# A change to a kernel

A Trainium2 kernel in raw Bass. Each change is traced through the code before it is run; then its result is given, and at the end why.

## The inputs

From the reference program:

~~~python
D_MODEL = 1024
BATCH = 1
SEQ = 512
DEPTH = 2
CHUNK = 64
NORM_EPS = 1e-6
FFN_HALF = 0.5
D_FF = 2816
A_HEAD_DIM = 64
A_WIDTH = D_MODEL // 2
A_HEADS = A_WIDTH // A_HEAD_DIM
W_LORA = 64
A_LORA = 64
G_LORA = 128
GN_EPS = 64e-5
A_PROJ = 3 * A_WIDTH + W_LORA + A_LORA + G_LORA
A_SPLITS = (A_WIDTH, 2 * A_WIDTH, 3 * A_WIDTH, 3 * A_WIDTH + W_LORA,
            3 * A_WIDTH + W_LORA + A_LORA)
B_WIDTH = D_MODEL // 2
B_BLOCKS = 8
B_BLOCK_DIM = B_WIDTH // B_BLOCKS
CONV_WIDTH = 4
LRU_C = 8.0
IN_PROJ = A_PROJ + 2 * B_WIDTH
C_HEAD_DIM = 64
C_HEADS = D_MODEL // C_HEAD_DIM
C_WIDTH = C_HEADS * C_HEAD_DIM
Q_BLOCK = 128
HEAD_DIM = 64
A_GROUPS = 4
A_WIDTH_2 = A_GROUPS * HEAD_DIM
A_CHUNK = 128
B_HEADS = 4
B_WIDTH_2 = B_HEADS * HEAD_DIM
RET_CHUNK = 128
ROPE_BASE = 10000.0
C_HEADS_2 = 8
C_KV_HEADS = 2
C_WIDTH_2 = C_HEADS_2 * HEAD_DIM
C_KV_WIDTH = C_KV_HEADS * HEAD_DIM
CMP_BLOCK = 32
CMP_STRIDE = 16
SEL_BLOCK = 64
N_SEL = 8
WINDOW = 512
CONV_WIDTH_2 = 3
def setup_inputs(seed=0):
    out = dict(first_inputs(seed))
    for name, value in second_inputs(seed + 1).items():
        if name != "x":
            out[name + "_2"] = value
    return out
def setup_inputs(seed=0):
    import zlib
    import numpy as np
    out = dict(_drawn_inputs(seed))
    spreads = {}
    factors = {'l0_k_k': 3.532, 'l0_gate_a_b': 8.0, 'l0_gate_x_b': 8.0}
    for name, (base, spread) in spreads.items():
        noise = np.random.default_rng([zlib.crc32(name.encode()), seed]).standard_normal(out[name].shape)
        drawn = base * np.exp(spread * noise) if base else spread * noise
        out[name] = __import__('jax').numpy.asarray(drawn.astype(out[name].dtype))
    for name, factor in factors.items():
        out[name] = (out[name] * factor).astype(out[name].dtype)
    return out
~~~

## The kernel

This version passes the check below. Parts that the changes do not touch are left out, as marked.

~~~python
import numpy as np
import concourse.bass as bass
from concourse import mybir
from contextlib import ExitStack
F32 = mybir.dt.float32
F32R = mybir.dt.float32r
ALU = mybir.AluOpType
ACT = mybir.ActivationFunctionType
AX = mybir.AxisListType.X
T = 512
D = 1024
DFF = 2816
NF = 22
CH = 8
NRAW = 4
NSPL = 4
# ... lines 17 to 31 left out
    at, out = 0, {}
# ... lines 33 to 36 left out
PC, NPC = param_columns()
# ... lines 38 to 86 left out
    at, where, arr = 0, {}, []
# ... lines 88 to 103 left out
    def did(self, *events):
        self.count += 1
        for event in events:
            self.table[event] = (self.handle.name, self.count)
        return self.handle
class Waits:
    def __init__(self, engine, handles, table):
        self.engine, self.handles, self.table, self.passed = engine, handles, table, {}
    def wait_ge(self, *events):
        for event in events:
            if not self.table:
                continue
            name, count = self.table[event]
            if self.passed.get(name, 0) < count:
                self.passed[name] = count
                self.engine.wait_ge(self.handles[name], count)
class Ring:
    def __init__(self, buffers):
        self.buffers, self.ended, self.held = buffers, [()] * len(buffers), set()
        self.all, self.at, self.where, self.former = tuple(range(len(buffers))), {}, {}, {}
    def plan(self, name, *ended, hold=False, group=None):
        group = group or self.all
        at = self.at.get(group, 0)
# ... lines 127 to 129 left out
        self.at[group] = at + 1
# ... lines 131 to 140 left out
PREP_AT = {7: [(0, 0)], 9: [(0, 1)], 10: [(0, 2)], 11: [(0, 3), (1, 0)], 12: [(1, 1)], 13: [(1, 2)],
           14: [(1, 3), (2, 0)], 15: [(2, 1)], 16: [(2, 2)], 17: [(2, 3), (3, 0)], 18: [(3, 1)], 19: [(3, 2)],
# ... lines 143 to 159 stand in the diff
    if not early:
        for m in range(8):
            for k in range(kt):
                yield m, k, k == 0, k == kt - 1
        return
    rest = [k for k in range(kt) if k not in early]
    for ks in (early, rest):
        for m in range(4):
            for k in ks:
                yield m, k, k == early[0], k == rest[-1]
    for m in range(4, 8):
        for k in range(kt):
            yield m, k, k == 0, k == kt - 1
# ... lines 173 to 192 left out
def build(nc, a, order, known):
    ctx = ExitStack()
    with ctx:
# ... lines 196 to 203 left out
        def place(name, cols, dt=F32, at=None):
            if at is None:
                at = cur[0]
                cur[0] += -(-cols * 4 // 32) * 32
            return nc.alloc_sbuf_tensor_at(name, [128, cols], dt, offset=at), at
        X, _ = place("X", 8 * T)
        RAW, _ = place("RAW", NRAW * CH * 128)
        SPH, _ = place("SPH", NSPL * CH * 128, F32R)
        SPL, _ = place("SPL", NSPL * CH * 128, F32R)
        HH, h_at = place("HH", 8 * T, F32R)
        HL, _ = place("HL", 8 * T, F32R)
        Yh, _ = place("Yh", 8 * T, at=h_at)
        AH, a_at = place("AH", NF * T, F32R)
        AL, _ = place("AL", NF * T, F32R)
        WK, _ = place("WK", 2 * NF * T, at=a_at)
        SCR, _ = place("SCR", 5 * T)
        ACC, _ = place("ACC", T)
        RS, _ = place("RS", T)
        ADA, _ = place("ADA", 1024)
        PCT, _ = place("PCT", NPC)
        CST, _ = place("CST", 3 * 128)
        MOD, _ = place("MOD", 96)
        SML, _ = place("SML", 48)
        LNM, _ = place("LNM", 48)
# ... lines 228 to 233 stand in the diff
        pe_done, act_done = signal("s_tensor_done"), signal("s_scalar_done")
        dve_done, pool_done = signal("s_vector_done"), signal("s_gpsimd_done")
# ... lines 236 to 251 left out
        def pc(name, i=0, n=1):
            return PCT[:, PC[name] + i:PC[name] + i + n]
        def xt(k):
            return X[:, k * T:(k + 1) * T]
        def wk(u, n=1):
            return WK[:, u * T:(u + n) * T]
# ... lines 258 to 272 left out
        rwkv = {"RM": ACC[:], "LW": [wk(26 + j) for j in range(4)], "R0": wk(26), "SA": wk(27), "KT": wk(28),
                "BT": wk(29), "MID": small[:, 0:16], "DD": small[:, 16:32], "DM": small[:, 32:48],
                "DE": small[:, 48:64], "S": small[:, 64:320], "LV": WK[:, 38 * T:38 * T + 480], "Y": [wk(12), RS[:]],
                "MX": {}, "KQ": [wk(36), SCR[:, 2 * T:3 * T]]}
        for hf in range(2):
            for i, name in enumerate(("MT", "RB", "RK")):
# ... lines 279 to 282 left out
               "TT": [(YLa if c < 2 else YLb)[:, c % 2 * 2 * T:(c % 2 + 1) * 2 * T] for c in range(4)]}
        def b8(m, n=8):
# ... lines 285 to 291 stand in the diff
                 "AT": [[wk(36 + 2 * i + h) for h in range(2)] for i in range(4)], "CONST": wk(24),
                 "IR": AL[:, 3 * T:3 * T + 128], "CA": AL[:, 3 * T + 128:3 * T + 256]}
# ... lines 294 to 296 left out
        def hyb_places(s):
# ... lines 298 to 302 left out
            H.update(C1=C1, PERM=C1[:, 0:128], CAUS=C1[:, 128:256], COS=C1[:, 256:768], SIN=C1[:, 768:1280],
# ... lines 304 to 312 left out
                     PTC=[RS[:], ACC[:]], PP=[WK[:, w1 + 2560 * i:w1 + 2560 * i + 2560] for i in range(2)],
# ... lines 314 to 316 left out
        def ahead_of(s, i):
            return BASE[s] + max(8, i + AHEAD)
# ... lines 319 to 323 left out
        def out_of(s):
            return Yh if s in NAMES or s in (CONV0, CONV1) else Y0 if s == MIX0 else Y1 if s == MIX1 else Ya
# ... lines 326 to 343 left out
        def plan_out(s, first_chunk, kt, ended):
            for n, (m, k, first, last) in enumerate(out_order(kt, EARLY_OUT.get(s))):
# ... lines 346 to 377 left out
        def plan_mix0():
# ... lines 379 to 390 left out
            plan_first(s, "proj", ended)
            ps.plan(("xsum", s), ("xln", s))
            for i in range(22):
                if i >= 6:
                    ps.plan(("proj", s, i), ended(i))
                    plan_chunk(BASE[s] + i)
                if i < 14:
                    scr.plan(("pc0", i), ("pw0", i), group=(0, 1))
                if i in BONUS_SUMS_AT:
                    ps.plan(("bonmm", BONUS_SUMS_AT[i]), ("bon", BONUS_SUMS_AT[i]))
                for j, q in PREP_AT.get(i, ()):
                    prep(j, q)
            def lru(j, part):
                if part == 1:
                    ps.plan(("ga", j), ("gta", j))
                    ps.plan(("gx", j), ("gtx", j))
                elif part == 2:
                    scr.plan(("gq", j), ("gm2", j), group=(4,))
            def inverse(p, i):
# ... lines 410 to 422 left out
            def chunk(c, i):
                if i < 3:
                    for hf in range(2):
                        nm = ("MT", "RB", "RK")[i]
                        ps.plan((nm, c, hf), (nm + "m", c, hf))
                elif i == 3:
                    ps.plan(("ktp", c), ("kt", c))
                    ps.plan(("btp", c), ("bt", c))
                elif i == 4:
                    for hf in range(2):
                        ps.plan(("r0p", c, hf), ("r0", c, hf))
                elif i == 5:
                    ps.plan(("sap", c), ("sa_", c))
                else:
                    ps.plan(("yp", c), ("yc", c))
                    ps.plan(("sp", c), ("sadd", c) if c < 3 else ("yc", c))
# ... lines 439 to 448 left out
            for i in range(STEPS_INV):
# ... lines 450 to 455 stand in the diff
            for what, c, i in recurrence_steps():
                if what == "inverse":
# ... lines 458 to 463 stand in the diff
        def plan_mix1():
            s = MIX1
            plan_first(s, "proj", lambda i: ("qk", i))
            ps.plan(("xsum", s), ("xln", s))
            for i in range(6, 16):
                ps.plan(("proj", s, i), ("qk", i))
# ... lines 470 to 496 left out
        def plan_conv(s):
            plan_first(s, "proj", lambda i: ("c2", s, i))
            for i in range(6, 2 * NF):
                ps.plan(("proj", s, i), ("c2", s, i))
# ... lines 501 to 505 left out
        def plan_hyb(s):
# ... lines 507 to 512 left out
            def pieces(at):
                for what, *x in HYB_PIECES.get(at, ()):
# ... lines 515 to 587 left out
        def tensor_program(e):
# ... lines 589 to 616 left out
            def project_first(s, wname, cols):
                for k in range(8):
# ... lines 619 to 621 left out
                    for i in range(6):
                        if k == 0:
                            w.wait_ge(*ps.before("proj", s, i))
# ... lines 625 to 629 left out
                    for i, (wh, used) in enumerate(halves):
                        mm = e.matmul(ps["proj", s, i][:], wh, hl, start=False, stop=k == 7)
                        if used or k == 7:
                            mm.then_inc(pe_done.did(*used, *([("proj", s, i)] if k == 7 else [])))
            def project(s, i, wname, c0):
                w.wait_ge(*ps.before("proj", s, i))
# ... lines 636 to 655 left out
            def project_out(s, wname, kt, pairs, ready):
                for m, k, first, last in out_order(kt, EARLY_OUT.get(s)):
# ... lines 658 to 671 left out
            def mean_and_squares(s):
                y7 = out_of(s)[:, 7 * T:8 * T]
                for name, acc, ready, last, made in (("ysum", ACC, ("yacc", s, 6), y7, ("yc", s, 7)),
                                                     ("yvar", RS, ("ysqs", s, 6), scr["yq", s, 7], ("ysq", s, 7))):
# ... lines 676 to 690 left out
            def conv(s):
# ... lines 692 to 698 left out
            def mix0(s):
                cols = [128 * m for m in MIX0_TILES]
                R, K, V, LO, GLO = [0, 1, 2, 3], [4, 5, 6, 7], [8, 9, 10, 11], 12, 13
                sm = wk(41, 3)
                def prep(j, q):
# ... lines 704 to 709 left out
                    elif q == 1:
                        w.wait_ge(("kq", j), *ps.before("kqmm", j))
                        e.matmul(ps["kqmm", j][:], BD, rwkv["KQ"][j % 2], start=True, stop=True).then_inc(
# ... lines 713 to 715 left out
                for i in range(6, 22):
                    project(s, i, "l0_w_in", cols[i])
                    if i in BONUS_SUMS_AT:
                        j = BONUS_SUMS_AT[i]
                        w.wait_ge(("rk_", j), *ps.before("bonmm", j))
                        e.matmul(ps["bonmm", j][:], BD, rwkv["KQ"][j % 2], start=True, stop=True).then_inc(
                            pe_done.did(("bonmm", j)))
                    for j, q in PREP_AT.get(i, ()):
# ... lines 724 to 730 stand in the diff
                            for h in (0, 64):
                                mm = e.matmul(ps[name, j][h:h + 64, :], sm[h:h + 64, o + 64 * j:o + 64 * j + 64],
                                              xc[h:h + 64, :], start=True, stop=True)
                            mm.then_inc(pe_done.did((name, j)))
                AA, KK = [14, 15, 16, 17], [18, 19, 20, 21]
                S, R0, SA, KT_, BT_ = rwkv["S"], rwkv["R0"], rwkv["SA"], rwkv["KT"], rwkv["BT"]
                MX = rwkv["MX"]
                def products(name, c, lt, rt):
                    cs = slice(128 * c, 128 * c + 128)
                    w.wait_ge(("prep_dd",), *ps.before(name, c, 0), *ps.before(name, c, 1))
# ... lines 741 to 747 left out
                def inverse(p, i):
# ... lines 749 to 815 left out
                def chunk(c, i):
# ... lines 817 to 851 left out
                    else:
                        w.wait_ge(("sa_", c), ("kt", c), ("bt", c), ("RBm", c, 1), ("RKm", c, 1))
                        w.wait_ge(*ps.before("yp", c), *ps.before("sp", c))
# ... lines 855 to 868 left out
                        for part, j in [(0, j) for j in range(4)] + [(part, j) for j in range(4) for part in (1, 2)]:
                            for hf in range(2):
# ... lines 871 to 874 left out
                                o = ps["yp", c][p0:p0 + 64, 128 * j:128 * j + 128]
# ... lines 876 to 884 left out
                        mm.then_inc(pe_done.did(("yp", c)))
# ... lines 886 to 899 left out
                        mm.then_inc(pe_done.did(("fg", c)))
                for i in range(STEPS_INV):
# ... lines 902 to 907 stand in the diff
                            for j in range(4):
                                mm = e.transpose(ps["vtp", c][:, 128 * j:128 * j + 128],
                                                 wk(V[j])[:, 128 * c:128 * c + 128], IDENT)
                            mm.then_inc(pe_done.did(("vtp", c)))
                for what, c, i in recurrence_steps():
                    if what == "inverse":
# ... lines 914 to 919 stand in the diff
                sum_rows(s, ("yacc", s, 6), scr["yq", s, 7], ("ysq", s, 7))
# ... lines 921 to 992 left out
            def hyb(s):
# ... lines 994 to 997 left out
                KB, QB, QC = [4, 5], [2, 3], [8, 9, 10, 11]
# ... lines 999 to 1166 left out
        def scalar_program(e):
            w = Waits(e, handles, known)
            halved = [0]
            def halve_to(c):
                while halved[0] <= min(c, a["chunks"] - 1):
                    n = halved[0]
                    w.wait_ge(("raw", item_of(n)), *([("used", n - NSPL)] if n >= NSPL else []))
                    q, r = n % NSPL * 1024, item_of(n) % NRAW * 1024
                    e.activation(SPH[:, q:q + 1024], RAW[:, r:r + 1024], ACT.Copy).then_inc(hi_ready.did(("hi", n)))
                    halved[0] += 1
            def ln_exp_table():
                e.preload_act_table_set("natural_log_exp_and_others")
            def rsqrt_of(src, out, eps, scale, first, second, load=True):
                if load:
                    ln_exp_table()
                e.activation(out, src, ACT.Ln, bias=eps, scale=scale).then_inc(act_done.did(first))
                w.wait_ge(first)
                e.activation(out, out, ACT.Exp, scale=-0.5).then_inc(act_done.did(second))
            def rsqrt_of_x(s, *free):
                w.wait_ge(("xsum", s), *free)
                rsqrt_of(ps["xsum", s][:], RS[:], EPS6, 1.0, ("xln", s), ("rs", s), s == 0)
            def squares_of_out(s):
                for m in range(8):
                    halve_to(ahead_of_out(s, m))
                    if m == 7:
                        ln_exp_table()
                    if m == 0:
                        w.wait_ge(("out", s, 0), ("xsum", s), *([("rcolp",)] if s == MIX1 else []))
                        e.activation(ACC[:], ps["out", s, 0][:], ACT.Square).then_inc(act_done.did(("ysq", s, 0)))
                    else:
                        w.wait_ge(("out", s, m), *scr.before("yq", s, m))
                        e.activation(scr["yq", s, m], ps["out", s, m][:], ACT.Square).then_inc(
                            act_done.did(("ysq", s, m)))
            def rsqrt_of_y(s, *free):
                w.wait_ge(("ysum", s), *free)
                rsqrt_of(ps["ysum", s][:], RS[:], EPS6, 1.0, ("yln", s), ("yrs", s), False)
            def next_tile(s, k, free):
# ... lines 1204 to 1206 left out
                if s in GAINS:
                    w.wait_ge(("x", s, k), free)
                    e.activation(hi, xt(k), ACT.Copy, scale=pc(GAINS[s], k)).then_inc(act_done.did(("hh", s, k)))
                    if k == 0:
                        w.wait_ge(*([("ysum", s - 1)] if s else []))
                        e.activation(ACC[:], xt(0), ACT.Square).then_inc(act_done.did(("xsq", s, 0)))
                    else:
                        w.wait_ge(*scr.before("xq", s, k))
                        e.activation(scr["xq", s, k], xt(k), ACT.Square).then_inc(act_done.did(("xsq", s, k)))
# ... lines 1216 to 1218 left out
            def next_tiles(s):
                for k in range(8):
                    next_tile(s, k, ("out", s - 1, 7))
                    if k % 2:
                        halve_to(BASE[s] + 3 + k // 2)
            def ffn(s):
                if s == 0:
                    halve_to(BASE[s] + 6)
                rsqrt_of_x(s, *rs_free(s))
                for m in range(NF):
                    halve_to(ahead_of(s, 2 * m + 1))
# ... lines 1230 to 1236 left out
            def mix0(s):
                om = SCRX
                s1, s2 = om[:, 16:20], om[:, 20:24]
                XB, GB = [30, 31, 32, 33], [34, 35, 36, 37]
                K, V, LO, GLO, AA, KK = [4, 5, 6, 7], [8, 9, 10, 11], 12, 13, [14, 15, 16, 17], [18, 19, 20, 21]
                LW, MX, KQ = rwkv["LW"], rwkv["MX"], rwkv["KQ"]
                rsqrt_of_x(s, *rs_free(s))
                w.wait_ge(("lam_min",))
# ... lines 1245 to 1250 stand in the diff
                        e.activation(LW[j], ps["sz", j][:], ACT.Tanh, scale=0.5, bias=pc("l0_w0", j)).then_inc(
                            act_done.did(("lw_t", j)))
# ... lines 1253 to 1261 stand in the diff
                        e.activation(LW[j], LW[j], ACT.Identity, scale=DECAY, bias=DECAY).then_inc(
                            act_done.did(("lw1", j)))
                    elif q == 1:
                        w.wait_ge(("kqmax", j))
                        ln_exp_table()
                        e.activation(KQ[j % 2], KQ[j % 2], ACT.Ln).then_inc(act_done.did(("kqln", j)))
                        w.wait_ge(("kqln", j))
                        e.activation(KQ[j % 2], KQ[j % 2], ACT.Exp, scale=-0.5).then_inc(
# ... lines 1270 to 1275 stand in the diff
                                     bias=om[:, 24 + j:25 + j]).then_inc(act_done.did(("kmul", j)))
                        w.wait_ge(("cwm", j), *scr.before("ex", j))
                        e.activation(scr["ex", j], scr["cw", j], ACT.Exp).then_inc(act_done.did(("ex", j)))
                        w.wait_ge(("lw2", j), ("de", j))
# ... lines 1280 to 1286 stand in the diff
                        e.activation(wk(m), scr["pc0", i], ACT.Copy, scale=om[:, m:m + 1]).then_inc(
                            act_done.did(("pa0", i)))
                    if i == 1:
                        w.wait_ge(("pw0", 0))
                        e.activation(wk(LO)[0:64, :], wk(LO)[0:64, :], ACT.Tanh).then_inc(act_done.did(("lo_tanh",)))
                    elif i == 14:
                        w.wait_ge(("pw0", 13))
                        e.activation(wk(GLO), wk(GLO), ACT.Tanh, scale=0.5).then_inc(act_done.did(("glo_t",)))
                    for j, q in PREP_AT.get(i, ()):
                        prep(j, q)
                w.wait_ge(("de", 3))
# ... lines 1298 to 1315 stand in the diff
                        e.activation(L["M2"], ps["gx", j][:], ACT.Tanh, scale=0.5, bias=pc("l0_gate_x_b", j)).then_inc(
                            act_done.did(("gtx", j)))
                    elif part == 2:
                        w.wait_ge(("lam8",), ("iu", j), ("gta", j))
                        e.activation(L["M2"], L["A"], ACT.Tanh, scale=s2[:, j:j + 1], bias=s2[:, j:j + 1]).then_inc(
                            act_done.did(("gt2", j)))
                        e.activation(L["A"], L["A"], ACT.Exp, scale=s1[:, j:j + 1], bias=s1[:, j:j + 1]).then_inc(
                            act_done.did(("a_", j)))
                        w.wait_ge(("a_", j), *scr.before("gq", j))
                        e.activation(scr["gq", j], L["A"], ACT.Square).then_inc(act_done.did(("a2", j)))
                    elif part == 3:
# ... lines 1327 to 1333 stand in the diff
                    if i == 1:
                        for hf in range(2):
                            w.wait_ge(("w0", p, hf), ("prep_dd",), *([("nm", 1, 4)] if p else []))
# ... lines 1337 to 1354 left out
                            e.activation(inv["T64"][c % 2][64:128, :], ps["nm", c, 6][64:128, :], ACT.Copy).then_inc(
                                act_done.did(("nmc", c, 6)))
# ... lines 1357 to 1363 stand in the diff
                            w.wait_ge(("r0p", c, hf))
                            e.activation(rwkv["R0"][:, 256 * hf:256 * hf + 256], ps["r0p", c, hf][:, 0:256],
                                         ACT.Copy).then_inc(act_done.did(("r0", c, hf)))
                    elif i == 5:
# ... lines 1368 to 1374 stand in the diff
                    y = rwkv["Y"][c % 2]
                    if i == 1:
                        w.wait_ge(("fy", c), *scr.before("fq", c))
                        e.activation(scr["fq", c], y, ACT.Square).then_inc(act_done.did(("fq", c)))
# ... lines 1379 to 1384 left out
                                     ACT.Copy).then_inc(act_done.did(("yhi", c)))
                for i in range(STEPS_INV):
# ... lines 1387 to 1392 stand in the diff
                            e.activation(wk(V[c]), ps["vtp", c][:], ACT.Copy).then_inc(act_done.did(("vt", c)))
                for what, c, i in recurrence_steps():
                    if what == "inverse":
# ... lines 1396 to 1401 stand in the diff
                rsqrt_of_y(s, ("pe0", 21), ("ml", 7))
                next_tiles(s + 1)
            def mix1(s):
                rsqrt_of_x(s, *rs_free(s))
                rcol = SCRX[:, 0:4]
                for i in range(6, 16):
                    halve_to(ahead_of(s, i - 4))
# ... lines 1409 to 1415 left out
                halve_to(ahead_of(s, 15))
# ... lines 1417 to 1437 left out
                for half in range(2):
                    halve_to(BASE[s] + 16 + 4 * half + 2 + AHEAD)
                    for c in range(4):
                        w.wait_ge(("vp", s, half, c), ("rcol",), *ah_free(s))
                        e.activation(wk(16 + 2 * c, 2)[:, 512 * half:512 * half + 512], ps["vp", s, half, c][:], ACT.Copy,
                                     scale=rcol[:, c:c + 1]).then_inc(act_done.did(("v", half, c)))
                halve_to(BASE[s] + 23 + AHEAD)
# ... lines 1445 to 1455 left out
            def scaled_out(s, l, o, *free):
                Y = out_of(s)
                def square(k):
                    w.wait_ge(("yc", s, k), *(scr.before("yq", s, k) if k else rs_free(s)))
                    e.activation(scr["yq", s, k] if k else RS[:], Y[:, k * T:(k + 1) * T], ACT.Square).then_inc(
                        act_done.did(("ysq", s, k)))
                for m in range(8):
                    halve_to(ahead_of_out(s, m))
# ... lines 1464 to 1466 left out
                    e.activation(Y[:, m * T:(m + 1) * T], ps["out", s, m][:], ACT.Copy, scale=modc(l, o, m)).then_inc(
# ... lines 1468 to 1473 left out
            def layer_norm(s, gname, bname):
                Y = out_of(s)
                w.wait_ge(("ysum", s), *scr.before("d2", s))
                e.activation(scr["d2", s], ps["ysum", s][:], ACT.Square).then_inc(act_done.did(("d2", s)))
# ... lines 1478 to 1490 left out
            def conv(s):
                l = (s - CONV0) // 2
                cwn, cbn = f"conv_w_2{l}", f"conv_b_2{l}"
                for m in range(NF):
                    halve_to(ahead_of(s, 2 * m + 1))
                    for i, mt, nm in ((2 * m, m, "g"), (2 * m + 1, NF + m, "u")):
                        g = scr[nm, s, m]
                        w.wait_ge(("proj", s, i), *scr.before(nm, s, m))
# ... lines 1499 to 1507 left out
            def hyb(s):
                l = (s - HYB0) // 2
                H = hyb_places(s)
                U, QB, GB, QC = [0, 1], [2, 3], [6, 7], [8, 9, 10, 11]
                def tile(i):
                    m = HYB_TILES[i]
                    if m in U or m in GB or m in QC:
                        f, sc = (ACT.Gelu_apprx_tanh, 1.0) if m in U else (ACT.Silu, 1.0) if m in GB else (ACT.Copy, 0.125)
                        w.wait_ge(("proj", s, i), *ah_free(s))
                        e.activation(wk(m), ps["proj", s, i][:], f, scale=sc).then_inc(act_done.did(("pj", s, m)))
                def pieces(at):
                    for what, *x in HYB_PIECES.get(at, ()):
# ... lines 1520 to 1524 left out
                        elif what == "sgmean":
                            for hf in range(2):
                                q = scr["sgq", s, hf].rearrange("p (c g d) -> p c g d", c=2, g=4)
                                w.wait_ge(("sgc", s), *scr.before("sgq", s, hf))
                                e.activation(q, H["VA"][:, 2 * hf:2 * hf + 2], ACT.Square).then_inc(
                                    act_done.did(("sgsq", s, hf)))
                        elif what == "rety":
# ... lines 1532 to 1534 left out
                            if j == 0:
                                ln_exp_table()
                                w.wait_ge(("sgr", s, 1))
                                e.activation(H["VV"], H["VV"], ACT.Ln, bias=EPS5, scale=1.0 / 64).then_inc(
                                    act_done.did(("sgln", s)))
                                w.wait_ge(("sgln", s))
                                e.activation(H["VV"], H["VV"], ACT.Exp, scale=-0.5).then_inc(act_done.did(("sgrs", s)))
                        elif what == "gmean":
                            j = x[0]
                            w.wait_ge(("gy", s, j), *scr.before("gq", s, j))
                            e.activation(scr["gq", s, j], wk(QB[j]), ACT.Square).then_inc(act_done.did(("gq", s, j)))
# ... lines 1546 to 1600 left out
                e.activation(H["GT"].rearrange("p (c x) -> p c x", c=4), gsrc, ACT.Tanh, scale=0.5).then_inc(
                    act_done.did(("gtt", s)))
                scores(0, 2)
                for m in range(8):
# ... lines 1605 to 1614 left out
                    if 1 <= m <= 4:
                        k = m - 1
                        w.wait_ge(("vp", s, 1, 3), ("sgo", s, k) if k < 2 else ("gnl0", s, k - 2))
                        e.activation(hp(k)[0], wk((U + QB)[k]), ACT.Copy).then_inc(act_done.did(("out_hi", s, k)))
# ... lines 1619 to 1634 left out
        def vector_program(e):
# ... lines 1636 to 1657 left out
            def halve_to(c):
                while halved[0] <= min(c, a["chunks"] - 1):
                    n = halved[0]
                    if n % 2 == 0 and 0 < n <= 2 * N_ADA:
                        ada(n // 2 - 1)
                    if n == 2 * N_ADA + 2:
                        mods(N_ADA // 8 - 1)
                    w.wait_ge(("hi", n))
                    q, r = n % NSPL * 1024, item_of(n) % NRAW * 1024
                    e.tensor_tensor(SPL[:, q:q + 1024], RAW[:, r:r + 1024], SPH[:, q:q + 1024].bitcast(F32),
                                    ALU.subtract).then_inc(lo_ready.did(("lo", n)))
                    halved[0] += 1
# ... lines 1670 to 1706 left out
            def postnorm(s, gname):
                Y = out_of(s)
                def scale(k):
                    y = Y[:, k * T:(k + 1) * T]
                    w.wait_ge(("yrs", s), ("y", s, k))
                    e.tensor_tensor(y, y, RS[:], ALU.mult).then_inc(dve_done.did(("ysc", s, k)))
# ... lines 1713 to 1725 left out
            def ffn(s):
                for m in range(NF):
                    halve_to(ahead_of(s, 2 * m + 1))
                    g, u = scr["g", s, m], scr["u", s, m]
                    w.wait_ge(("proj", s, 2 * m), ("rs", s), *scr.before("g", s, m))
                    e.tensor_tensor(g, ps["proj", s, 2 * m][:], RS[:], ALU.mult).then_inc(
                        dve_done.did(("gate", s, m)))
                    w.wait_ge(("proj", s, 2 * m + 1), *scr.before("u", s, m))
                    e.tensor_tensor(u, ps["proj", s, 2 * m + 1][:], RS[:], ALU.mult).then_inc(
# ... lines 1735 to 1741 left out
            def mix0(s):
# ... lines 1743 to 1745 left out
                R, K, V, LO, GLO = [0, 1, 2, 3], [4, 5, 6, 7], [8, 9, 10, 11], 12, 13
                AA, KK, BON = [14, 15, 16, 17], [18, 19, 20, 21], [22, 23, 24, 25]
                XB, GB = [30, 31, 32, 33], [34, 35, 36, 37]
                LW, RM = rwkv["LW"], rwkv["RM"]
# ... lines 1750 to 1760 left out
                h.then_inc(dve_done.did(("halved_b",)))
                def mix(i):
                    m = MIX0_TILES[i]
                    w.wait_ge(("pa0", i))
                    e.scalar_tensor_tensor(wk(m)[:, 1:T], scr["pc0", i][:, 0:T - 1], pc("l0_mu", m), wk(m)[:, 1:T],
                                           ALU.mult, ALU.add).then_inc(dve_done.did(("pw0", i)))
                def bonus(j):
                    w.wait_ge(("bonmm", j), ("pw0", 9 + j))
                    e.tensor_tensor(wk(BON[j]), ps["bonmm", j][:], wk(V[j]), ALU.mult).then_inc(
                        dve_done.did(("bon", j)))
                def prep(j, q):
                    if q == 0:
                        return
                    kq, cw = rwkv["KQ"][j % 2], scr["cw", j]
                    if q == 1:
# ... lines 1776 to 1779 left out
                        e.tensor_scalar(kq, ps["kqmm", j][:], 1e-24, None, ALU.max).then_inc(
# ... lines 1781 to 1790 left out
                    elif q == 2:
                        w.wait_ge(("kqrs", j), ("kk0", j))
                        e.tensor_tensor(wk(KK[j]), wk(KK[j]), kq, ALU.mult).then_inc(dve_done.did(("kk1", j)))
                        w.wait_ge(("kmul", j))
                        e.tensor_tensor(wk(K[j]), wk(K[j]), kq, ALU.mult).then_inc(dve_done.did(("k1", j)))
                        w.wait_ge(("k1", j), ("pw0", 5 + j))
                        e.scalar_tensor_tensor(kq, wk(R[j]), pc("l0_r_k", j), wk(K[j]), ALU.mult, ALU.mult).then_inc(
# ... lines 1798 to 1800 left out
                    else:
# ... lines 1802 to 1807 left out
                        w.wait_ge(("enx", j))
                        e.tensor_tensor(wk(K[j]), wk(K[j]), cw, ALU.mult).then_inc(dve_done.did(("kcw", j)))
# ... lines 1810 to 1816 stand in the diff
                        e.tensor_tensor(scr["pc0", i], ps["proj", s, i][:], RS[:], ALU.mult).then_inc(
                            dve_done.did(("pe0", i)))
                    else:
                        e.tensor_tensor(wk((XB + GB)[i - 14]), ps["proj", s, i][:], RS[:], ALU.mult).then_inc(
                            dve_done.did(("pe0", i)))
# ... lines 1822 to 1835 left out
                    for j, q in PREP_AT.get(i, ()):
                        prep(j, q)
# ... lines 1838 to 1844 stand in the diff
                        for d in (1, 2, 3):
                            done = ("conv", j) if d == 3 else ("conv", j, d)
                            w.wait_ge(former)
                            e.scalar_tensor_tensor(xc[:, d:T], x[:, 0:T - d], pc("l0_conv_w", 4 * (3 - d) + j),
                                                   xc[:, d:T], ALU.mult, ALU.add).then_inc(dve_done.did(done))
                            former = done
                    elif part == 1:
                        w.wait_ge(("gtx", j), ("conv", j))
                        e.scalar_tensor_tensor(L["U"], L["M2"], 1.0, L["U"], ALU.add, ALU.mult).then_inc(
                            dve_done.did(("iu", j)))
                    elif part == 2:
                        w.wait_ge(("a2", j))
                        e.scalar_tensor_tensor(L["M2"], scr["gq", j], 1.0, L["M2"], ALU.add, ALU.mult).then_inc(
                            dve_done.did(("gm2", j)))
                    elif part == 3:
                        w.wait_ge(("sqrt", j), ("iu", j))
                        e.scalar_tensor_tensor(L["M2"], L["U"], 0.5, L["M2"], ALU.mult, ALU.mult).then_inc(
                            dve_done.did(("u_", j)))
                        w.wait_ge(("u_", j))
                        e.tensor_tensor_scan(L["U"], L["A"], L["M2"], 0.0, ALU.mult, ALU.add).then_inc(
                            dve_done.did(("h_", j)))
                        w.wait_ge(("gelu", j), ("h_", j))
                        e.tensor_tensor(wk(GB[j]), wk(GB[j]), L["U"], ALU.mult).then_inc(dve_done.did(("yb", j)))
                    else:
                        hi, lo = hp(4 + j)
                        w.wait_ge(("mh", 4 + j))
                        e.tensor_tensor(lo, wk(GB[j]), hi.bitcast(F32), ALU.subtract).then_inc(
                            dve_done.did(("ml", 4 + j)))
                S, MX, LV = rwkv["S"], rwkv["MX"], rwkv["LV"]
# ... lines 1874 to 1880 left out
                def inverse(p, i):
                    lv, pair = i // 2, (2 * p, 2 * p + 1)
                    if i == 0:
                        for c in pair:
                            for hf in range(2):
                                w.wait_ge(("lt", c), ("lv",), ("proj", s, 21))
# ... lines 1887 to 1932 left out
                                          ).then_inc(dve_done.did(("w", c, 6)))
                def chunk(c, i):
# ... lines 1935 to 1941 stand in the diff
                        w.wait_ge(("yp", c), ("state", c))
                        e.tensor_tensor(S, S, ps["sp", c][:, 0:256], ALU.add).then_inc(dve_done.did(("sadd", c)))
                        dd = DD.rearrange("p (j c) -> p j c", c=4)[:, :, c:c + 1].broadcast_to([128, 4, 64])
                        w.wait_ge(("sadd", c), ("prep_dd",))
                        e.tensor_tensor(Sv, Sv, dd, ALU.mult).then_inc(dve_done.did(("state", c + 1)))
# ... lines 1947 to 1949 left out
                def norm(c, i):
# ... lines 1951 to 1967 left out
                    elif i == 4:
                        w.wait_ge(("yhi", c), ("fo", c))
                        e.tensor_tensor(Rc[:, :, cs], v4(y), Kc[:, :, cs].bitcast(F32), ALU.subtract).then_inc(
                            dve_done.did(("ylo", c)))
                bonus(3)
                for i in range(STEPS_INV):
# ... lines 1974 to 1984 stand in the diff
                postnorm(s, "l0_mix_post_g")
            def mix1(s):
                for i in range(16):
                    halve_to(ahead_of(s, i))
                    w.wait_ge(("proj", s, i), ("rs", s), *ah_free(s))
                    e.scalar_tensor_tensor(wk(i), ps["proj", s, i][:], 0.125 if i < 8 else 1.0, RS[:], ALU.mult,
# ... lines 1991 to 2012 left out
                halve_to(BASE[s] + 23 + AHEAD)
# ... lines 2014 to 2024 left out
            def residual_out(s):
# ... lines 2026 to 2035 left out
                def add_squares(k):
                    w.wait_ge(("ysq", s, k), ("ysqs", s, k - 1) if k > 1 else ("ysq", s, 0))
                    e.tensor_tensor(RS[:], RS[:], scr["yq", s, k], ALU.add).then_inc(dve_done.did(("ysqs", s, k)))
                for m in range(8):
                    halve_to(ahead_of_out(s, m))
# ... lines 2041 to 2061 left out
            def layer_norm(s):
                Y = out_of(s)
                w.wait_ge(("yvar", s), ("d2", s))
                e.tensor_tensor(RS[:], ps["yvar", s][:], scr["d2", s], ALU.subtract).then_inc(dve_done.did(("var", s)))
# ... lines 2066 to 2070 left out
                def scale(k):
                    if k < 8:
                        y = Y[:, k * T:(k + 1) * T]
                        w.wait_ge(("yrs", s), ("yz", s, k))
                        e.tensor_tensor(y, y, RS[:], ALU.mult).then_inc(dve_done.did(("ysc", s, k)))
# ... lines 2076 to 2086 left out
            def conv(s):
# ... lines 2088 to 2106 left out
            def hyb(s):
                l = (s - HYB0) // 2
                H = hyb_places(s)
                U, QB, GB = [0, 1], [2, 3], [6, 7]
# ... lines 2111 to 2115 left out
                def tile(i):
                    w.wait_ge(("proj", s, i), *ah_free(s))
                    e.tensor_copy(wk(HYB_TILES[i]), ps["proj", s, i][:]).then_inc(
# ... lines 2119 to 2132 left out
                def pieces(at):
                    for what, *x in HYB_PIECES.get(at, ()):
# ... lines 2135 to 2222 left out
                        elif what == "sgp":
# ... lines 2224 to 2231 left out
                            w.wait_ge(("sgb", s, j), ("pj", s, U[j]))
                            e.tensor_tensor(wk(U[j]), q, wk(U[j]), ALU.mult).then_inc(dve_done.did(("sgo", s, j)))
# ... lines 2234 to 2294 left out
                for m in range(8):
# ... lines 2296 to 2315 left out
                    if 1 <= m <= 4:
# ... lines 2317 to 2319 left out
                        e.tensor_tensor(lo, wk((U + QB)[k]), hi.bitcast(F32), ALU.subtract).then_inc(
# ... lines 2321 to 2491 left out
    pc = np.zeros((128, NPC), np.float32)
# ... lines 2493 to 2545 left out
    pc, sm1, sm2 = small_arrays(inputs)
# ... lines 2547 to 2556 left out
~~~

## The check

Each version is built for the chip and then run in the instruction-level simulator with its race detector on. The run must end, and the outputs must be finite and agree with the reference within bounds. A version can fail by a data race, a semaphore race, a deadlock, NaN or inf, wrong values, a read of memory that it has not written, or a refusal by the build. The simulator fills memory that was never written with NaN and refuses most reads of bytes that still belong to an earlier tile.

## Change 1, to the kernel above

~~~diff
--- before.py
+++ after.py
@@ -143,17 +143,23 @@
            20: [(3, 3)]}
 BONUS_SUMS_AT, BONUS_AT = {12: 0, 15: 1, 18: 2, 21: 3}, {13: 0, 16: 1, 19: 2}
 LRU_AT = {0: [(0, 0), (1, 0)], 1: [(0, 1), (1, 1)], 2: [(0, 2), (1, 2)], 3: [(0, 3), (1, 3)],
-          4: [(0, 4), (1, 4), (2, 0), (3, 0)], 5: [(2, 1), (3, 1)], 6: [(2, 2), (3, 2)], 7: [(2, 3), (3, 3)],
-          8: [(2, 4), (3, 4)]}
+          4: [(0, 4), (1, 4)], 6: [(2, 0)], 8: [(3, 0)]}
+FIRST_CHUNK_AT, HALVED_AT = {9: 0, 10: 1, 11: 2, 12: 3}, {4: 18, 5: 19, 7: 20, 13: 21}
+LRU_CHUNK_AT = {(0, 4): [(2, 1)], (0, 5): [(2, 2)], (0, 6): [(2, 3)], (1, 0): [(3, 1)], (1, 1): [(3, 2)],
+                (1, 2): [(3, 3)], (1, 4): [(2, 4), (3, 4)]}
+INVERSE_AT = {at: n for n, at in enumerate([(0, 4), (0, 5), (0, 6)] + [(1, i) for i in range(7)]
+                                         + [(2, i) for i in range(4)])}
 STEPS_INV, STEPS_CHUNK, STEPS_NORM = 14, 7, 5
 def recurrence_steps():
     for c in range(4):
-        for i in range(STEPS_CHUNK):
-            if c < 2:
-                yield "inverse", 1, STEPS_CHUNK * c + i
+        for i in range(4 if c == 0 else 0, STEPS_CHUNK):
+            if (c, i) in INVERSE_AT:
+                yield "inverse", 1, INVERSE_AT[c, i]
             yield "chunk", c, i
             if c and 0 < i <= STEPS_NORM:
                 yield "norm", c - 1, i - 1
+            for j, part in LRU_CHUNK_AT.get((c, i), ()):
+                yield "lru", j, part
     for i in range(STEPS_NORM):
         yield "norm", 3, i
 def out_order(kt, early):
@@ -228,6 +234,7 @@
         Ya, _ = place("Ya", 8 * T, at=a_at)
         YLa, _ = place("YLa", 4 * T, at=h_at)
         YLb, _ = place("YLb", 4 * T, at=h_at + 8 * T * 4)
+        YLc, _ = place("YLc", 2 * T, at=h_at + 14 * T * 4)
         SCRX = SML[:, 16:48]
         assert cur[0] <= nc.sbuf_usable_end, cur[0] - nc.sbuf_usable_end
         banks = [ctx.enter_context(nc.psum_tensor(f"ps{i}", [128, 512], F32)) for i in range(8)]
@@ -285,7 +292,9 @@
             return m.rearrange("p (o x) -> p o x", o=1).broadcast_to([128, n, 32])
         def u8(x, rows=slice(0, 128), first=0, n=32):
             return x[rows].rearrange("p (u x) -> p u x", u=8)[:, :, first:first + n]
-        lru_places = [{"M2": wk(26), "A": wk(27), "U": wk(12)}, {"M2": wk(28), "A": wk(29), "U": RS[:]}]
+        lru_places = [{"M2": wk(26), "A": wk(27), "U": wk(12)}, {"M2": wk(28), "A": wk(29), "U": RS[:]},
+                      {"M2": YLc[:, T:2 * T], "A": Yh[:, 7 * T:8 * T], "U": YLc[:, 0:T]},
+                      {"M2": YLc[:, T:2 * T], "A": Yh[:, 7 * T:8 * T], "U": Yh[:, 6 * T:7 * T]}]
         Y0 = WK[:, 14 * T:22 * T]
         stick = {"SP": [[WK[:, 26 * T + 1280 * (2 * i + h):26 * T + 1280 * (2 * i + h + 1)] for h in range(2)]
                         for i in range(2)],
@@ -450,6 +459,8 @@
                 inverse(0, i)
                 for j, part in LRU_AT.get(i, ()):
                     lru(j, part)
+                if i in FIRST_CHUNK_AT:
+                    chunk(0, FIRST_CHUNK_AT[i])
                 if i == 1:
                     for c in range(4):
                         ps.plan(("vtp", c), ("vt", c))
@@ -458,6 +469,8 @@
                     inverse(c, i)
                 elif what == "chunk":
                     chunk(c, i)
+                elif what == "lru":
+                    lru(c, i)
                 else:
                     norm(c, i)
             plan_postnorm(s, BASE[s] + 22, 8)
@@ -724,7 +737,7 @@
                         prep(j, q)
                 def lru(j, part):
                     if part == 1:
-                        xc = lru_places[j % 2]["U"]
+                        xc = lru_places[j]["U"]
                         w.wait_ge(("conv", j), ("sm1",))
                         for name, o in (("ga", SM1["gaw"]), ("gx", SM1["gxw"])):
                             w.wait_ge(*ps.before(name, j))
@@ -902,6 +915,8 @@
                     inverse(0, i)
                     for j, part in LRU_AT.get(i, ()):
                         lru(j, part)
+                    if i in FIRST_CHUNK_AT:
+                        chunk(0, FIRST_CHUNK_AT[i])
                     if i == 1:
                         for c in range(4):
                             w.wait_ge(("bon", 3), *ps.before("vtp", c))
@@ -914,6 +929,8 @@
                         inverse(c, i)
                     elif what == "chunk":
                         chunk(c, i)
+                    elif what == "lru":
+                        lru(c, i)
                     else:
                         norm(c, i)
                 project_out(s, "l0_w_out", 8, mixed, lambda k: ("ylo", 3) if k < 4 else ("ml", k))
@@ -1245,6 +1262,10 @@
                 e.activation(s2, s2, ACT.Exp).then_inc(act_done.did(("lam_exp",)))
                 w.wait_ge(("lam_exp",))
                 e.activation(s2, s2, ACT.Ln, bias=ONE).then_inc(act_done.did(("lam_ln",)))
+                def squares(j):
+                    w.wait_ge(("pw0", 1 + j), *([("bonmm", j - 2)] if j >= 2 else ()))
+                    e.activation(KQ[j % 2], wk(K[j]), ACT.Square, scale=pc("l0_k_k", j)).then_inc(
+                        act_done.did(("kq", j)))
                 def prep(j, q):
                     if q == 0:
                         w.wait_ge(("sz", j), ("halved_b",))
@@ -1253,9 +1274,8 @@
                         w.wait_ge(("sa", j))
                         e.activation(wk(AA[j]), ps["sa", j][:], ACT.Tanh, scale=0.5, bias=pc("l0_a0", j)).then_inc(
                             act_done.did(("aa_t", j)))
-                        w.wait_ge(("pw0", 1 + j), *([("bonmm", j - 2)] if j >= 2 else ()))
-                        e.activation(KQ[j % 2], wk(K[j]), ACT.Square, scale=pc("l0_k_k", j)).then_inc(
-                            act_done.did(("kq", j)))
+                        if j == 0:
+                            squares(0)
                         e.activation(wk(KK[j]), wk(K[j]), ACT.Copy, scale=pc("l0_k_k", j)).then_inc(
                             act_done.did(("kk0", j)))
                         w.wait_ge(("lw_t", j))
@@ -1270,6 +1290,8 @@
                             act_done.did(("kqrs", j)))
                         w.wait_ge(("lw2", j))
                         e.activation(LW[j], LW[j], ACT.Exp).then_inc(act_done.did(("lwe", j)))
+                        if j < 3:
+                            squares(j + 1)
                     elif q == 2:
                         w.wait_ge(("kk1", j), ("ka1",))
                         e.activation(KQ[j % 2], wk(AA[j]), ACT.Identity, scale=om[:, 28 + j:29 + j],
@@ -1280,7 +1302,7 @@
                         e.activation(scr["cw", j], scr["cw", j], ACT.Exp, scale=-1.0).then_inc(
                             act_done.did(("enx", j)))
                 for i in range(22):
-                    halve_to(ahead_of(s, i))
+                    halve_to(ahead_of(s, min(i, 17)))
                     m = MIX0_TILES[i]
                     if i < 14:
                         w.wait_ge(("pe0", i), ("om",), *ah_free(s))
@@ -1298,18 +1320,18 @@
                 e.activation(rwkv["DM"], rwkv["MID"], ACT.Exp).then_inc(act_done.did(("dm",)))
                 e.activation(rwkv["DE"], rwkv["DE"], ACT.Exp).then_inc(act_done.did(("dex",)))
                 def lru(j, part):
-                    L = lru_places[j % 2]
+                    L = lru_places[j]
                     if part == 0:
                         if j == 0:
                             for n in range(4):
                                 w.wait_ge(("pe0", 18 + n))
                                 e.activation(wk(GB[n]), wk(GB[n]), ACT.Gelu_apprx_tanh).then_inc(
                                     act_done.did(("gelu", n)))
-                        w.wait_ge(("pe0", 14 + j), ("pe0", 21), ("prep_dd",), *([("ml", 2 + j)] if j >= 2 else []))
+                        w.wait_ge(("pe0", 14 + j), ("pe0", 21), ("prep_dd",), ("proj", s, 21))
                         e.activation(L["U"], wk(XB[j]), ACT.Identity, scale=pc("l0_conv_w", 12 + j),
                                      bias=pc("l0_conv_b", j)).then_inc(act_done.did(("xc", j)))
                     elif part == 1:
-                        w.wait_ge(("ga", j), ("halved_b",))
+                        w.wait_ge(("ga", j), ("halved_b",), *([("h_", 2)] if j == 3 else []))
                         e.activation(L["A"], ps["ga", j][:], ACT.Tanh, scale=0.5, bias=pc("l0_gate_a_b", j)).then_inc(
                             act_done.did(("gta", j)))
                         w.wait_ge(("gx", j))
@@ -1327,7 +1349,7 @@
                         w.wait_ge(("gm2", j))
                         e.activation(L["M2"], L["M2"], ACT.Sqrt).then_inc(act_done.did(("sqrt", j)))
                     else:
-                        w.wait_ge(("yb", j), ("proj", s, 21))
+                        w.wait_ge(("yb", 3 if j == 2 else j), ("proj", s, 21))
                         e.activation(hp(4 + j)[0], wk(GB[j]), ACT.Copy).then_inc(act_done.did(("mh", 4 + j)))
                 def inverse(p, i):
                     pair = (2 * p, 2 * p + 1)
@@ -1357,7 +1379,7 @@
                 def chunk(c, i):
                     if i == 3:
                         for name, dst, done in (("ktp", rwkv["KT"], "kt"), ("btp", rwkv["BT"], "bt")):
-                            w.wait_ge((name, c), ("prep_dd",), *([("yp", c - 1)] if c else [("ml", 7)]))
+                            w.wait_ge((name, c), ("prep_dd",), *([("yp", c - 1)] if c else [("ml", 5)]))
                             e.activation(dst, ps[name, c][:], ACT.Copy).then_inc(act_done.did((done, c)))
                     elif i == 4:
                         for hf in range(2):
@@ -1368,7 +1390,7 @@
                         w.wait_ge(("sap", c))
                         e.activation(rwkv["SA"], ps["sap", c][:], ACT.Copy).then_inc(act_done.did(("sa_", c)))
                     elif i == 6:
-                        w.wait_ge(("yp", c), *([("ylo", c - 2)] if c >= 2 else [("ml", 7)]))
+                        w.wait_ge(("yp", c), *([("ylo", c - 2)] if c >= 2 else [("ml", 5)]))
                         e.activation(rwkv["Y"][c % 2], ps["yp", c][:], ACT.Copy).then_inc(act_done.did(("yc", c)))
                 Kc = AH[:, 4 * T:8 * T].rearrange("p (j t) -> p j t", j=4)
                 def norm(c, i):
@@ -1387,6 +1409,10 @@
                     inverse(0, i)
                     for j, part in LRU_AT.get(i, ()):
                         lru(j, part)
+                    if i in FIRST_CHUNK_AT:
+                        chunk(0, FIRST_CHUNK_AT[i])
+                    if i in HALVED_AT:
+                        halve_to(ahead_of(s, HALVED_AT[i]))
                     if i == 1:
                         for c in range(4):
                             w.wait_ge(("vtp", 3))
@@ -1396,6 +1422,8 @@
                         inverse(c, i)
                     elif what == "chunk":
                         chunk(c, i)
+                    elif what == "lru":
+                        lru(c, i)
                     else:
                         norm(c, i)
                 squares_of_out(s)
@@ -1810,7 +1838,7 @@
                         e.scalar_tensor_tensor(wk(AA[j]), wk(AA[j]), 0.5, cw, ALU.mult, ALU.mult).then_inc(
                             dve_done.did(("aacw", j)))
                 for i in range(22):
-                    halve_to(ahead_of(s, i))
+                    halve_to(ahead_of(s, min(i, 17)))
                     w.wait_ge(("proj", s, i), ("rs", s), *ah_free(s))
                     if i < 14:
                         w.wait_ge(*scr.before("pc0", i))
@@ -1838,7 +1866,7 @@
                 w.wait_ge(("dm",), ("dex",))
                 e.tensor_tensor(DD[:, 0:15], DE[:, 0:15], DM[:, 1:16], ALU.mult).then_inc(dve_done.did(("prep_dd",)))
                 def lru(j, part):
-                    L = lru_places[j % 2]
+                    L = lru_places[j]
                     if part == 0:
                         x, xc = wk(XB[j]), L["U"]
                         former = ("xc", j)
@@ -1935,7 +1963,7 @@
                     if i < 3:
                         name = ("MT", "RB", "RK")[i]
                         for hf in range(2):
-                            w.wait_ge((name, c), *([("yp", c - 1)] if c else [("ml", 7)]))
+                            w.wait_ge((name, c), *([("yp", c - 1)] if c else [("ml", 5), ("conv", 3)]))
                             e.tensor_tensor(v4(MX[name, hf]), v4(ps[name, c, hf][:]), bc4(strict if i == 0 else incl),
                                             ALU.mult).then_inc(dve_done.did((name + "m", c, hf)))
                     elif i == 6 and c < 3:
@@ -1974,11 +2002,17 @@
                     inverse(0, i)
                     for j, part in LRU_AT.get(i, ()):
                         lru(j, part)
+                    if i in FIRST_CHUNK_AT:
+                        chunk(0, FIRST_CHUNK_AT[i])
+                    if i in HALVED_AT:
+                        halve_to(ahead_of(s, HALVED_AT[i]))
                 for what, c, i in recurrence_steps():
                     if what == "inverse":
                         inverse(c, i)
                     elif what == "chunk":
                         chunk(c, i)
+                    elif what == "lru":
+                        lru(c, i)
                     else:
                         norm(c, i)
                 copies_of_out(s)
~~~

### Trace

1. The diff, hunk by hunk.
- Schedules: LRU columns 2 and 3 start at inverse steps 6 and 8 and finish between recurrence chunks. Chunk 0 steps 0–3 move to inverse steps 9–12. Weight halving moves to steps 4, 5, 7, 13. The second inverse is respread.
- `YLc`: an alias of 2T columns at `h_at + 14 * T * 4`.
- `lru_places`: four entries, the new ones in the HH/HL region.
- Planner, tensor, scalar and vector: calls for chunk 0 and "lru".
- Scalar: `squares(j)` is hoisted, the halving cap becomes `min(i, 17)`, and waits change in LRU parts 0, 1, 4 and chunk steps 3 and 6.
- Vector: the same cap, the same index, and a new wait for the MX masks.

2. Space. HH and HL are 8T columns each. `h_at + 14T*4` is tile 6 of HL, so `YLc` covers HL tiles 6 and 7 and ends with HL. `Yh` tiles 6 and 7 are HH tiles 6 and 7. The cursor does not advance.

3. Loop coverage. `INVERSE_AT` has 3 + 7 + 4 = 14 keys, giving inverse steps 0..13, equal to `STEPS_INV`. Chunk 0 yields steps 4..6, and steps 0..3 come from `FIRST_CHUNK_AT`: none is missing or doubled. Inverse 13 is yielded just before chunk (2,3), ahead of chunk 2's steps 4 and 5. Columns 2 and 3 each get parts 0 through 4. The generator yields `"lru", j, part`, and all four consumers call `lru(c, i)`. The planner has inverse, lru, chunk, vtp within a step, as does the tensor program, so ring order matches issue order there.

4. Are the new LRU buffers free of projection reads? HH/HL hold the projection operands. Part 0 now waits `("proj", s, 21)`, and `xc` 2 writes HL6 after it. Later scalar writes of A (HH7) and M2 (HL7) follow that wait on the same engine. TT occupies YLa/YLb, tiles 0–3. Other inverse placements are partly left out. The old code already put `mh`/`ml` 6 and 7 in these tiles by inverse step 8, kept until `project_out`. That leaves no room for a recurrence buffer there afterwards. The earlier use at step 6 closes only against printed tenants.

5. Sharing between columns 2 and 3. They share A and M2. Column 3's first write to A is `gta` 3, behind `("h_", 2)`. `h_2` is the scan that reads A and M2, and it follows `u_2`; scalar's own Square of A produced `a2`, which `gm2` and hence `h_2` needed. M2 is written next on the same queue behind the same wait. Vector issues `h_2` at (0,6); scalar waits for it at (1,0). No cycle.

6. Do the final copies destroy a live buffer? `mh` 6 writes HH6, which is column 3's U. Part 4 for j=2 waits `("yb", 3)`, vector's last read of that U. The gate matmuls reading U preceded `iu` 3 through `gta`/`gtx`. `ml` 6 writes HL6, column 2's U, after `yb` 2. `mh` 7 writes HH7, A, after `yb` 3 and so after `h_3`. `ml` 7 writes HL7 after the same scan. Both part 4 calls sit at (1,4), after part 3 of column 3 at (1,2). `project_out` still waits `("ml", k)`.

7. Chunk 0's relaxed waits: is `ml` 5 enough for KT, BT, R0, SA and Y? KT/BT are wk28/29, column 1's M2 and A. R0/SA are wk26/27, column 0's. Y is wk12 or RS, the two old U buffers. Columns 2 and 3 no longer touch any of them. Since `ml` 4 and `ml` 5 complete after both columns' scans, this closes. R0 and SA rely on scalar having passed the step 3 wait.

8. MX has six T-wide results, two halves for each of MT, RB and RK; its placement is left out. The new wait, `("ml", 5), ("conv", 3)`, covers XB (wk30–33) read by the convolutions and GB 0 and 1 (wk34–35) read by `ml` 4 and 5. A placement over GB 2 or 3 would break, since `yb` 2 and 3 come later. The six tiles covered by the wait match the six results in number, but the address itself is not visible.

9. Hoisted squares. `squares(2)` runs at i=12 in `prep(1, 1)` and waits `bonmm` 0. The tensor program issues `bonmm` 0 at i=12 before `kqmm` 1, and scalar has already waited `kqmax` 1, so no cycle arises. `squares(3)` at i=15 needs `bonmm` 1, issued at i=15 before `kqmm` 2. `squares(1)` at i=9 writes SCR slot 2. Its printed earlier users were row-sum squares, finished before `rs`. Each `squares(j)` still precedes `k1` of the same j, which rewrites K[j]. The input wait `("pw0", 1 + j)` travels with the code.

10. Halving. Does cap 17 starve projection 21? Scalar and vector reach `BASE + 17 + AHEAD` before the projections end, and projection 21 needs `BASE + 21`. AHEAD is left out. The value 4 fits: `("used", n - NSPL)` then names tile i itself. Under 4, the deferred indices 18..21 are chunks 22..25, output weights only, whose `used` waits name tiles 18..21. A smaller AHEAD would deadlock, but no printed line gives one. The two engines halve at identical steps.

11. Ring pressure. `ga`/`gx` are replanned at (0,4) and (1,0), in tensor order; `gq` keeps group (4,). Does `gq` 3 at (1,1) wait on a norm scratch that ends later? Printed `fq` belongs to norm step 1, at (1,2), after it. Norm's planning lines are left out, so this rests on the printed use. Operand dtype stays F32 for the new U views, as with wk.

12. Weighing. No certain fault appears on printed lines. The riskiest new access is `mh` 6 overwriting column 3's U, closed by `("yb", 3 if j == 2 else j)`; next is the MX write, closed by `("ml", 5), ("conv", 3)` if MX lies where that wait implies. A remaining failure would most likely be a race over an unseen placement. The forecast is a pass.

Verdict before the run: it passes the check (chance of passing: 79 in 100).

### Result

The version passed the check. It also gave the right result on a Trainium2 chip.

## Why change 1 passed

A near version failed with a data race:

~~~text
RaceCondition: Single-core race (core 0)
WRITE(WK_58) without proper synchronization with prior op READ(WK_58) which is DVE instruction #451, but this WRITE is only synchronized with DVE instructions through #450.
[cut]
~~~

From that version to this one:

~~~diff
--- before.py
+++ after.py
@@ -1964,5 +1964,5 @@
                         name = ("MT", "RB", "RK")[i]
                         for hf in range(2):
-                            w.wait_ge((name, c), *([("yp", c - 1)] if c else [("ml", 5)]))
+                            w.wait_ge((name, c), *([("yp", c - 1)] if c else [("ml", 5), ("conv", 3)]))
                             e.tensor_tensor(v4(MX[name, hf]), v4(ps[name, c, hf][:]), bc4(strict if i == 0 else incl),
                                             ALU.mult).then_inc(dve_done.did((name + "m", c, hf)))
~~~

The rule comes from the code and the message: a wait on an event covers its engine only up to that event's count. The tightest place is the first chunk's masks on the vector engine.

In the old order every column finished first, so `[("ml", 7)]` came after every convolution and covered them. Now `8: [(3, 0)]` puts column 3's convolutions at inverse step 8, `FIRST_CHUNK_AT` puts the first mask at step 9, and `("ml", 5)`, issued at step 4, lies before those convolutions. The added `("conv", 3)` restores the cover.

The near version lacks only that event. Its message names a write to `WK_58` ordered through DVE #450, with the read at #451. That read is likely the `d == 3` convolution of column 3, which reads `wk(XB[3])`. It waits on the `d == 2` event, which would be #450. The write is likely a mask into `MX`, whose placement is left out. Both sit on one engine, and the checker does not accept queue order as cover. The Trainium skill (TensorE: Matmul & The Clock Gate) calls the VectorE queue strict FIFO, and its page VectorE: DVE Perf Modes warns that the DRAIN after each op does not make a same-engine read after a write safe. It does not say so for a write after a read; no run of the near version on a chip is shown.

The trace in hindsight. Step 8 decided it: it tied `("ml", 5), ("conv", 3)` to the convolutions' reads of XB, which is the line the near version lacks. It did not state that `ml` 5 now precedes column 3's convolutions in vector order.



Step 8 inferred the `MX` placement from six tiles matching six results. Steps 4 and 6 took tiles for `mh` and `ml` 6 and 7 from an `hp` that is left out, step 10 assumed an `AHEAD` of 4, and step 11 lacked the norm's planning lines. The pass settles that these doubts led to no reported race or deadlock; it does not show the left-out values.

To carry over. When interleaving moves some reads later than the event that a buffer's next writer waits for, check that the weakened wait still counts past the last of those reads, even when reader and writer share the vector engine.
